# A change to a kernel

A Trainium2 kernel in raw Bass. Each change is traced through the code before it is run; then its result is given, and at the end why.

## The inputs

From the reference program:

~~~python
D_MODEL = 1024
BATCH = 1
SEQ = 256
DEPTH = 2
CTX_LEN = 256
GRID_W = 64
MLA_H = 6
Q_RANK = 256
KV_RANK = 128
NOPE_D = 64
ROPE_D = 32
V_D = 64
QK_D = NOPE_D + ROPE_D
ROPE_BASE = 10000.0
ML_H = 4
ML_D = 96
ML_W = ML_H * ML_D
ML_CONV = 3
ML_CHUNK = 64
NA_H = 4
NA_D = 64
NA_W = NA_H * NA_D
WIN_R = 8
WIN_C = 16
MLA_W = MLA_H * V_D
D_MIX = MLA_W + ML_W + NA_W
SPLIT_SIZES = (Q_RANK, KV_RANK, ROPE_D, ML_W, ML_W, 4 * ML_H, NA_W, NA_W, NA_W)
N_IN = Q_RANK + KV_RANK + ROPE_D + 2 * ML_W + 4 * ML_H + 3 * NA_W
N_EXPERTS = 16
N_GROUPS = 4
EXPERTS_PER_GROUP = N_EXPERTS // N_GROUPS
TOP_K = 2
D_FF_EXPERT = 256
Q_BLOCK = 128
EPS = 1e-6
kernel_name = "hybrid_mla_mlstm_natten_moe_dit"
~~~

The reference program's inputs, by name, type and shape:

~~~text
x: float32 [1, 256, 1024]
c: float32 [1, 1024]
ctx: float32 [1, 256, 1024]
c_ctx: float32 [1024]
w_mod: float32 [2, 1024, 6144]
b_mod: float32 [2, 6144]
norm1_g: float32 [2, 1024]
norm2_g: float32 [2, 1024]
w_in: float32 [2, 1024, 1968]
w_out: float32 [2, 1024, 1024]
mla_qnorm_g: float32 [2, 256]
mla_w_uq: float32 [2, 256, 576]
mla_kvnorm_g: float32 [2, 128]
mla_w_ukv: float32 [2, 128, 768]
mla_q_g: float32 [2, 96]
mla_k_g: float32 [2, 96]
ml_conv_w: float32 [2, 3, 384]
ml_conv_b: float32 [2, 384]
ml_w_q: float32 [2, 4, 96, 96]
ml_w_k: float32 [2, 4, 96, 96]
ml_w_v: float32 [2, 4, 96, 96]
ml_gate_b: float32 [2, 16]
ml_norm_g: float32 [2, 384]
ml_skip: float32 [2, 384]
na_q_g: float32 [2, 64]
na_k_g: float32 [2, 64]
na_rpb: float32 [2, 4, 15, 31]
router_w: float32 [1024, 16]
router_b: float32 [16]
moe_w1: float32 [2, 16, 1024, 256]
moe_w3: float32 [2, 16, 1024, 256]
moe_w2: float32 [2, 16, 256, 1024]
~~~

## The kernel

This version passes the check below. Parts that the changes do not touch are left out, as marked.

~~~python
from contextlib import ExitStack
import numpy as np
import concourse.bass as bass
from concourse import mybir
F32 = mybir.dt.float32
U32 = mybir.dt.uint32
ALU = mybir.AluOpType
ACT = mybir.ActivationFunctionType
AX = mybir.AxisListType
P = 128
D = 1024
KD = D // P
DEPTH = 2
L = 256
T = 4
TOK = T * P
EPS = 1e-6
Q_RANK, KV_RANK, ROPE_D, NOPE_D, V_D = 256, 128, 32, 64, 64
QK_D = NOPE_D + ROPE_D
# ... lines 20 to 25 stand in the diff
WIN_R, WIN_C = 8, 16
# ... lines 27 to 30 left out
OFF_Z = OFF_U + ML_W
OFF_G = OFF_Z + ML_W
# ... lines 33 to 59 left out
def rounds(l):
    if l < DEPTH - 1:
        return [(e,) for e in range(N_E)]
    return [(e, e + N_E // 2) for e in range(N_E // 2)]
# ... lines 64 to 93 left out
def weight_pieces():
    out = []
    out += [("modk", 0, i) for i in range(MOD_FIRST)]
# ... lines 97 to 103 stand in the diff
    return [("mod", l, i) for i in range(MOD_FIRST, MODS)] + [("mod", l + 1, i) for i in range(MOD_FIRST)
# ... lines 105 to 111 left out
def spread(steps, fill):
    out, done = [], 0
# ... lines 114 to 139 left out
def make_schedule():
    s = []
    for l in range(DEPTH):
        tq = tiles_q(l)
        sq = sorted({t // 2 for t in tq})
        if l == 0:
# ... lines 146 to 148 left out
            for i in range(1, MOD_FIRST):
# ... lines 150 to 164 stand in the diff
        s += [("mgrid", l, 0, 0), ("mgrid", l, 0, 1), ("mst", l, 0), ("mmul", l, 0, 0)]
        for h in range(ML_H):
# ... lines 167 to 169 left out
            s += [late[h], ("mev", l, h, 0)] + ([("mhn", l, h - 1)] if h else [])
# ... lines 171 to 173 left out
            s += [("mev", l, h, 1), ("mln", l, h), turn(late[h])]
        late = late[ML_H:]
        n = MLN_MODS[l]
# ... lines 177 to 183 stand in the diff
            prep += ([("cT", l, t)] if now else []) + ([("uqn", l, t - 1)] if last else [])
            prep += ([("uqk", l, t)] if now else []) + ([("qkT", l, t - 1)] if last else [])
            prep += [("uqs", l, t)] if now else []
        late = late[n:]
        fill = [[p] + ([turn(late[i - 1])] if i else []) for i, p in enumerate(late)]
        if fill:
            fill.append([turn(late[-1])])
# ... lines 191 to 229 left out
def build(nc, a):
# ... lines 231 to 234 left out
    home, before, last_in = [], [], {}
# ... lines 236 to 248 left out
    def add(key, piece=None):
# ... lines 250 to 252 left out
    for st in schedule:
# ... lines 254 to 272 left out
        elif k in ("gT", "cols", "iota"):
# ... lines 274 to 300 left out
        elif k == "nT":
            add(st)
        elif k in ("S", "ET"):
# ... lines 304 to 306 left out
        elif k == "gbc":
            add(st + (0,))
# ... lines 309 to 315 stand in the diff
        elif k == "xT":
# ... lines 317 to 340 left out
    with ctx:
        def sb(name, cols, parts=P):
            return ctx.enter_context(nc.sbuf_tensor(name, [parts, cols], F32))
        def sem(name):
            return ctx.enter_context(nc.semaphore(name))
        bank = [ctx.enter_context(nc.psum_tensor(f"bank{i}", [P, 512], F32)) for i in range(8)]
        def view(reg, off, *shape, parts=P):
            n = int(np.prod(shape))
            ap = reg[0:parts, off:off + n]
            if len(shape) == 2:
                return ap.rearrange("p (a b) -> p a b", a=shape[0])
            if len(shape) == 3:
                return ap.rearrange("p (a b c) -> p a b c", a=shape[0], b=shape[1])
            return ap
        X = sb("X", T * D)
        Xv = view(X, 0, T, D)
        WORK = sb("WORK", 4096)
        XS = view(WORK, 0, T, D)
        H = sb("H", 4608)
# ... lines 360 to 375 stand in the diff
        QTM = [view(M, 1536 + 576 * i, MLA_H, QK_D) for i in (0, 1)]
        KTM = [view(M, 2688 + 576 * i, MLA_H, QK_D) for i in (0, 1)]
        QT = view(M, 3840, MLA_H, TOK, parts=QK_D)
        KT = view(M, 6912, MLA_H, TOK, parts=QK_D)
        VV = PRv[:, :, 0:MLA_H * V_D].rearrange("p t (h e) -> p t h e", h=MLA_H)
        XG = [view(M, 1024 * i, D) for i in (0, 1, 2)]
        OH = [view(M, 3072 + 64 * k, T * N_E) for k in (0, 1)]
        PICK = view(M, 3328, T * N_E)
        PROD = view(M, 3392, T * N_E)
        ASSIGN = view(M, 3456, T * N_E)
        TABS = view(M, 3520, N_E, 4)
# ... lines 387 to 399 left out
        NKT = view(N_R, 1024, 2, TOK)
        BIAS = view(N_R, 2048, 2, NA_H, L)
        RINGW = sb("RINGW", SLOTS * 4096)
        W2R = sb("W2R", 2 * 2048)
# ... lines 404 to 418 left out
        COLS = sb("COLS", 3 * P)
# ... lines 420 to 428 left out
        SEAT = sb("SEAT", DIRECT * 2 * T)
        ROPE = sb("ROPE", 2 * 2 * ROPE_D + 16 + 8 * T)
# ... lines 431 to 433 left out
        BC = sb("BC", 2 * 352 + 16)
        GEMC = sb("GEMC", 4 * T * ML_H)
        GC = view(GEMC, 0, 4, T, ML_H)
        ST = sb("ST", 256)
# ... lines 438 to 443 stand in the diff
        LASTC = sb("LASTC", 16)
# ... lines 445 to 447 left out
        PAIRU = IDX[:, 2 * T + N_E:2 * T + 2 * N_E]
# ... lines 449 to 455 stand in the diff
        bc_nk = lambda l: BC[:, 352 * l + 256:352 * l + 320]
# ... lines 457 to 461 left out
        h2_rows = nc.dram_tensor("h2_rows", [TOK, D], F32, kind="Internal").ap()
        slots = [nc.dram_tensor(f"slots_{l}", [CAP * N_E, 4], F32, kind="Internal").ap() for l in range(DEPTH)]
        pairs = nc.dram_tensor("pairs", [2 * TOK, D], F32, kind="Internal").ap()
# ... lines 465 to 467 left out
        modk_used = sem("modk_used")
        w2_loaded = [sem(f"w2_loaded_{i}") for i in range(6)]
# ... lines 470 to 475 stand in the diff
        bias_loaded = [sem(f"bias_loaded_{l}") for l in range(DEPTH)]
# ... lines 477 to 496 left out
        uc_ready = sem("uc_ready")
# ... lines 498 to 501 left out
        hn_ready = sem("hn_ready")
# ... lines 503 to 521 left out
        mlt_ready = sem("mlt_ready")
# ... lines 523 to 539 left out
        def bank_of(key):
            return bank[job_at[key] % RING]
        def full_of(key):
            n = job_at[key]
            return full[n % RING], n // RING + 1
        def free_of(key):
            n = job_at[key]
            return free[n % RING], n // RING + 1
        def slot(p):
            h = home[piece_at[p]]
            return WORK[:, :] if h == SLOTS else M[:, 0:4096] if h > SLOTS else RINGW[:, 4096 * h:4096 * (h + 1)]
# ... lines 551 to 572 left out
        norm_n, mv_n, conv_n, mqk_n = order("norm"), order("mv"), order("conv"), order("mqk")
# ... lines 574 to 612 left out
            return ST[:, 240 + 4 * (h % 2):244 + 4 * (h % 2)]
# ... lines 614 to 620 stand in the diff
        def exps(u):
# ... lines 622 to 638 left out
        def rstd_width(s):
# ... lines 640 to 642 left out
                return len(tiles_q(s[1]))
# ... lines 644 to 655 stand in the diff
        W2B = [W2R[:, 0:2048], W2R[:, 2048:4096], PR[:, 0:2048], PR[:, 2048:4096], N_R[:, 2048:4096], X[:, 0:2048]]
        w2_home, w2_user, used, user = {}, {}, [0] * 6, [None] * 6
        for l in range(DEPTH):
            for n, e in enumerate(e for es in rounds(l) for e in es):
# ... lines 660 to 665 left out
        def _(sp):
            def load_mod(p, done):
                c = 512 * p[2]
                sp.dma_start(slot(p).rearrange("p (k n) -> p k n", k=KD),
                             a["w_mod"][p[1]].rearrange("(k p) n -> p k n", p=P)[:, :, c:c + 512]).then_inc(done, 16)
# ... lines 671 to 674 left out
            def dense_weights(l):
# ... lines 676 to 678 left out
                with sp.If(over > 0):
                    sp.wait_ge(*full_of(("y", l, len(rounds(l)) - 1, 1)))
                    with sp.Fori(0, N_E) as e:
                        sp.wait_ge(dn[l]["acc"], e * nt + 1)
                        w13 = RINGW[:, 0:4096].rearrange("p (k n) -> p k n", k=KD)
                        w2 = RINGW[:, 4096:6144].rearrange("p (k n) -> p k n", k=2)
# ... lines 685 to 689 left out
                        sp.dma_start(w2, a["moe_w2"][l][e].rearrange("(k p) n -> p k n", p=P)).then_inc(
# ... lines 691 to 700 left out
            for i, p in enumerate(pieces):
                if p[0] == "w_u" and p[1]:
                    dense_weights(p[1] - 1)
                if p[0] == "w_z":
                    if p[1]:
# ... lines 706 to 713 stand in the diff
                if i == 0:
# ... lines 715 to 732 left out
                dst, k, l = slot(p), p[0], p[1]
                done = slot_loaded[home[i]]
                w_in = a["w_in"][l].rearrange("(k p) n -> p k n", p=P)
                if k == "modk":
                    sp.dma_start(dst.rearrange("p (k n) -> p k n", k=2),
                                 a["w_mod"][l].rearrange("(k p) n -> p k n", p=P)[:, 2 * p[2]:2 * p[2] + 2, 0:4 * 512]
                                 ).then_inc(done, 16)
                elif k == "mod":
                    load_mod(p, done)
                elif k in ("w_u", "w_z", "w_A", "w_B", "w_C"):
# ... lines 743 to 757 stand in the diff
                        done, 16)
                    sp.dma_start(dst[:, KD * FF:2 * KD * FF],
                                 a["moe_w3"][l, e].rearrange("(p k) f -> p (k f)", p=P)).then_inc(done, 16)
                    for e in w2_after(l, e) if p != ("w13", DEPTH - 1, 0) else []:
                        if w2_user[(l, e)] and w2_user[(l, e)][0] == l:
                            sp.wait_ge(*full_of(last_job_of_piece[("w2",) + w2_user[(l, e)]]))
# ... lines 764 to 777 left out
        def _(pool):
            step = [0]
            def link(ins):
                step[0] += 1
                ins.then_inc(pool_step, 1)
                pool.wait_ge(pool_step, step[0])
# ... lines 784 to 791 left out
            for l in range(DEPTH):
                for dst, name in ((bc_qg(l), "mla_q_g"), (bc_kg(l), "mla_k_g"), (bc_nq(l), "na_q_g"),
                                  (bc_nk(l), "na_k_g"), (bc_gb(l), "ml_gate_b")):
                    pool.dma_start(dst, a[name][l].partition_broadcast(P)).then_inc(params_loaded, 16)
# ... lines 796 to 836 left out
            for s in schedule:
# ... lines 838 to 841 left out
                    pool.tensor_tensor(r[:, 0:w], m[:, 0:w], POOL_HALF[:, 0:w], ALU.pow).then_inc(rstd_ready, 1)
# ... lines 843 to 848 stand in the diff
                    load_bias(l)
                elif k == "mgrid":
                    _, _, h, d = s
                    sign = 1 if d == 0 else -1
                    for i, t in enumerate(tiles_q(l)[::2]):
# ... lines 854 to 891 left out
        def _(act):
            step = [0]
            def link(ins):
                step[0] += 1
                ins.then_inc(act_step, 1)
                act.wait_ge(act_step, step[0])
# ... lines 898 to 901 left out
            def pack(r0, r1, c, n, src):
                act.dma_start(PACK[r0:r1, c:c + n], src).then_inc(pack_loaded, 16)
            for l in range(DEPTH):
                r = 64 * l
                pack(r, r + 48, 0, P, a["b_mod"][l].rearrange("(r p) -> r p", p=P))
                pack(r + 48, r + 56, 0, P, a["norm1_g"][l].rearrange("(r p) -> r p", p=P))
                pack(r + 56, r + 64, 0, P, a["norm2_g"][l].rearrange("(r p) -> r p", p=P))
                pack(16 + 3 * l, 18 + 3 * l, P, P, a["mla_qnorm_g"][l].rearrange("(r p) -> r p", p=P))
# ... lines 910 to 917 stand in the diff
                k, l = s[0], layer_of(s)
                if k == "mod":
# ... lines 920 to 923 left out
                    act.activation(MROW[n % 2], bank_of(s)[:, :], ACT.Copy).then_inc(free_of(s)[0], 1)
# ... lines 925 to 934 left out
                elif k == "hT" and s[4] % 2:
# ... lines 936 to 938 left out
                    for i in (0, 1):
                        kk = 2 * kp + i
                        ins = act.activation(HT[:, kk, st * L:(st + 1) * L], bank_of(s)[:, i * L:(i + 1) * L],
                                             ACT.Identity, scale=AMv[l][:, w - 1, kk, st:st + 1],
                                             bias=MODv[l][:, 24 * (w - 1) + kk, st:st + 1])
# ... lines 944 to 950 stand in the diff
                    act.activation(PRv[:, s[3], c:c + n], bank_of(s)[:, 0:n], ACT.Copy).then_inc(free_of(s)[0], 1)
# ... lines 952 to 958 stand in the diff
                    fa = GEM[:, 0:2, :]
                    link(act.activation(fa, fa, ACT.Exp, scale=-1.0))
                    act.activation(fa, fa, ACT.Ln, bias=1.0).then_inc(lf_ready, 1)
                    act.wait_ge(em_in, l + 1)
                    act.activation(GEM[:, 2:4, :], GEM[:, 2:4, :], ACT.Exp, scale=-1.0).then_inc(em_ready, 1)
                elif k == "mv" and s[2] % 2:
                    act.wait_ge(*full_of(s))
                    act.activation(MV[:, s[2], :, 0:ML_D],
                                   bank_of(s)[:, 0:ML_W].rearrange("p (h e) -> p h e", h=ML_H),
                                   ACT.Copy).then_inc(free_of(s)[0], 1)
                elif k == "conv":
                    act.wait_ge(conv_acc, conv_n[s])
                    act.activation(conv_tmp(s), UC[:, s[2], :], ACT.Tanh).then_inc(conv_tanh, 1)
                elif k == "mqk":
# ... lines 973 to 976 left out
                    act.activation(MK[:, s[2], :], bank_of(key)[0:ML_D, :], ACT.Copy,
                                   scale=ML_D ** -0.5).then_inc(free_of(key)[0], 1)
                elif k == "mgrid":
                    _, _, h, d = s
                    mu = bank_of(s)
# ... lines 982 to 988 stand in the diff
                            ins = act.activation(grid(l, h, d, j, t0, t1), mu[:, t0 * P:t1 * P], ACT.Exp,
# ... lines 990 to 1005 left out
                elif k == "cnorm":
                    t = s[2]
                    m = ssq_cols(s)
                    act.wait_ge(*free_of(("pP", l, "A", t)))
# ... lines 1010 to 1018 left out
                elif k == "uqk":
# ... lines 1020 to 1024 left out
                    if isq:
                        for i in (0, 1):
                            key = s + ("q", i)
                            act.wait_ge(*full_of(key))
                            act.activation(QTM[t % 2][:, 3 * i:3 * i + 3, :],
                                           bank_of(key)[:, 0:288].rearrange("p (h e) -> p h e", h=3),
                                           ACT.Copy).then_inc(free_of(key)[0], 1)
# ... lines 1032 to 1038 left out
                    act.activation(VV[:, t, 3:6, :], kvv[:, :, NOPE_D:], ACT.Copy).then_inc(free_of(key)[0], 1)
# ... lines 1040 to 1047 left out
                elif k == "nT":
# ... lines 1049 to 1053 left out
                    act.activation(NKT[:, :, t * P:(t + 1) * P], bk[:, 2:4, :], ACT.Copy).then_inc(free_of(s)[0], 1)
                elif k == "qkT":
                    for key in qkT_jobs(s):
                        if key[3] == "k":
                            act.wait_ge(*full_of(key))
                            hh = 3 * key[4]
                            act.activation(KT[:, hh:hh + 3, s[2] * P:(s[2] + 1) * P],
                                           bank_of(key)[0:QK_D, 0:384].rearrange("p (h t) -> p h t", h=3),
                                           ACT.Copy).then_inc(free_of(key)[0], 1)
                elif k == "S":
# ... lines 1064 to 1068 left out
                        act.wait_ge(pv_done, pv_at[("mpv", l, ML_H - 1, 1)])
# ... lines 1070 to 1076 stand in the diff
                    u = UNIT_AT[s[1:]]
# ... lines 1078 to 1082 left out
                    act.activation(turned(u)[:, 0:nkt, :].rearrange("p a b -> p (a b)"),
                                   bank_of(s)[:, 0:nkt * P], ACT.Copy).then_inc(free_of(s)[0], 1)
                elif k == "router":
                    act.wait_ge(*full_of(s))
                    act.activation(RROW[:, 0:L], bank_of(s)[0:N_E, 0:L], ACT.Tanh, scale=0.5).then_inc(
                        free_of(s)[0], 1)
                elif k == "gbc":
                    for i in (0, 1):
                        act.wait_ge(*full_of(s + (i,)))
                        act.activation(GB[:, s[3], 512 * i:512 * i + 512], bank_of(s + (i,))[:, :],
                                       ACT.Copy).then_inc(free_of(s + (i,))[0], 1)
                elif k == "gbc2":
                    act.wait_ge(resid_ready, resid_at[("wo", l, tiles_q(l)[-1])])
                    for st in sorted({t // 2 for t in tiles_q(l)}):
                        for i in (0, 1):
                            key = s + (st, i)
                            act.wait_ge(*full_of(key))
                            act.activation(GB[:, st, 512 * i:512 * i + 512], bank_of(key)[:, :],
                                           ACT.Copy).then_inc(free_of(key)[0], 1)
                elif k == "h2T":
                    _, _, t, n = s
                    act.wait_ge(*full_of(s))
                    act.activation(h2_row(l, t).rearrange("p (k j) -> p j k", k=KD)[:, 64 * n:64 * n + 64, :],
                                   bank_of(s)[:, :].rearrange("p (j k) -> p j k", k=KD), ACT.Copy).then_inc(
# ... lines 1107 to 1111 left out
                elif k == "xT":
# ... lines 1113 to 1116 left out
                    act.activation(XGT[n % 2][:, 4:8, :].rearrange("p k t -> p (k t)"), bank_of(s + (1,))[:, :],
                                   ACT.Copy).then_inc(free_of(s + (1,))[0], 1)
                elif k == "ab":
# ... lines 1120 to 1123 left out
                    act.activation(TH[n % 2], bank_of(s)[:, 0:FF], ACT.Tanh, scale=0.5).then_inc(moe_tanh, 1)
                elif k == "yT":
# ... lines 1126 to 1130 left out
                    act.activation(HIDT[n % 2].rearrange("p k t -> p (k t)"), bank_of(key)[:, 0:FF],
                                   ACT.Copy).then_inc(free_of(key)[0], 1)
                elif k == "y":
# ... lines 1134 to 1138 left out
                    if s[2] < DIRECT:
                        act.wait_ge(index_ready, l + 1)
                        act.activation(YO[n % 2][:, 512:1024], bank_of(key)[:, :], ACT.Copy,
                                       scale=TABS[:, s[2], 1:2]).then_inc(free_of(key)[0], 1)
                    else:
                        act.activation(YO[n % 2][:, 512:1024], bank_of(key)[:, :], ACT.Copy).then_inc(
# ... lines 1145 to 1155 left out
                elif k == "dense":
                    nt = len(tiles_q(l))
                    over = act.value_load(OVER[0:1, :])
                    with act.If(over > 0):
                        with act.Fori(0, N_E) as e:
                            for i in range(nt):
                                act.wait_ge(dn[l]["ab"], e * nt + (i + 1))
                                act.activation(TH[0], bank[0][:, 0:FF], ACT.Tanh, scale=0.5).then_inc(
# ... lines 1164 to 1166 left out
        def _(pe):
# ... lines 1168 to 1171 left out
            def flip(out, in_):
                k = in_.shape[0]
                return pe.transpose(out, in_, IDENT[0:k, 0:k])
# ... lines 1175 to 1181 left out
            flip(bank[7][:, 0:16], CIN[0:16, :]).then_inc(cond_full, 1)
            pe.wait_ge(csilu_ready, 2)
            for s in schedule:
                k, l = s[0], layer_of(s)
                tq = tiles_q(l)
                c0 = 0 if l < DEPTH - 1 else L
# ... lines 1188 to 1226 left out
                elif k == "hT":
# ... lines 1228 to 1230 left out
                    for i in (0, 1):
                        for tt in (0, 1):
                            kk = 2 * kp + i
# ... lines 1234 to 1236 left out
                elif k in ("pu", "pz"):
# ... lines 1238 to 1240 left out
                    if k == "pu" and s[2] == 0:
                        for st in (0, 1):
                            for kp in range(4):
                                pe.wait_ge(*free_of(("hT", l, 1, st, kp)))
# ... lines 1245 to 1251 stand in the diff
                    _, _, w, t = s
# ... lines 1253 to 1255 left out
                    wv = slot(("w_" + w, l))[:, 0:KD * n].rearrange("p (k n) -> p k n", k=KD)
                    c, nn = p_cols(s)
                    off = c - CHUNK[w][2]
                    for kk in range(KD):
# ... lines 1260 to 1269 left out
                elif k == "cols":
                    open_bank(s)
                    pe.wait_ge(rows_ready, l + 1)
                    for q in range(4):
                        for t in range(T):
                            o = (q * T + t) * ML_H
                            ins = flip(bank_of(s)[:, o:o + ML_H], GEM[:, q, t * P:(t + 1) * P])
                    ins.then_inc(full_of(s)[0], 1)
                elif k == "mv":
                    t = s[2]
# ... lines 1280 to 1302 stand in the diff
                    pe.wait_ge(*free_of(("mqk", l, h, "k")))
                    for j in range(T):
                        q0 = c0 if j < 2 else L
# ... lines 1306 to 1319 left out
                elif k == "mpv":
# ... lines 1321 to 1327 left out
                    for t in tq:
                        js = [j for j in range(T) if allowed(d, t, j)]
                        for j in js:
                            ins = pe.matmul(acc[:, t * 97:t * 97 + 97], grid(l, h, d, j, t, t + 1),
# ... lines 1332 to 1342 stand in the diff
                    open_bank(s)
                    pe.wait_ge(cn_ready, cn_n[("cnorm", l, t)])
                    for c in range(0 if t in tq else 2, 3):
                        ins = flip(bank_of(s)[:, c * P:(c + 1) * P], PRv[:, t, c * P:(c + 1) * P])
# ... lines 1347 to 1373 left out
                elif k == "nT":
                    t = s[2]
                    open_bank(s)
                    pe.wait_ge(na_ready, nan_n[("nan", l, t)])
# ... lines 1378 to 1380 left out
                elif k == "S":
# ... lines 1382 to 1384 left out
                    if h == 0 and t == tq[0]:
                        for tt in range(T):
# ... lines 1387 to 1389 left out
                            else:
                                pe.wait_ge(*free_of(("nT", l, tt)))
                    if b == 0:
                        q, kk = QT[:, h, t * P:(t + 1) * P], KT[:, h, 0:nk]
                    else:
                        r = (h % 2) * NA_D
                        q = NQT[r:r + NA_D, h // 2, t * P:(t + 1) * P]
                        kk = NKT[r:r + NA_D, h // 2, 0:nk]
                    pe.matmul(bank_of(s)[:, 0:nk], q, kk, start=True, stop=True).then_inc(full_of(s)[0], 1)
# ... lines 1399 to 1407 left out
                elif k == "PV":
# ... lines 1409 to 1414 left out
                    for i in range(nkt):
                        for j, w in ((0, u - 1), (1, u)):
                            hh = h - 1 + j
# ... lines 1418 to 1441 left out
                        ins.then_inc(full_of(key)[0], 1)
# ... lines 1443 to 1461 stand in the diff
                    open_bank(s)
                    for kp in range(4):
                        pe.wait_ge(*free_of(("hT", l, 2, st, kp)))
                    for kk in range(KD):
                        ins = pe.matmul(bank_of(s)[0:N_E, 0:L], RW[:, kk, :], HT[:, kk, st * L:(st + 1) * L],
                                        start=kk == 0, stop=kk == KD - 1)
# ... lines 1468 to 1563 left out
                elif k == "dense":
# ... lines 1565 to 1567 left out
                    with pe.If(over > 0):
# ... lines 1569 to 1572 left out
                        w2 = RINGW[:, 4096:6144].rearrange("p (k n) -> p k n", k=2)
# ... lines 1574 to 1594 left out
        def _(dve):
            step = [0]
            def link(ins):
                step[0] += 1
                ins.then_inc(dve_step, 1)
                dve.wait_ge(dve_step, step[0])
# ... lines 1601 to 1607 left out
            dve.tensor_copy(COLS[:, :], bank[6][:, 0:3 * P]).then_inc(cols_ready, 1)
# ... lines 1609 to 1615 stand in the diff
                return m[:, 0:w], r[:, 0:w]
# ... lines 1617 to 1620 left out
            for s in schedule:
                k, l = s[0], layer_of(s)
                tq = tiles_q(l)
                c0 = 0 if l < DEPTH - 1 else L
                if k == "modT":
# ... lines 1626 to 1628 left out
                    parts = bank_of(s)[:, :].rearrange("p (c g m) -> p c m g", c=4, g=4)[:, :, 0:2, :]
# ... lines 1630 to 1642 left out
                elif k == "norm":
# ... lines 1644 to 1647 left out
                    dve.tensor_scalar(mm, m[:, 0:1], 1.0 / D, EPS, ALU.mult, ALU.add).then_inc(mean_ready, 1)
                    dve.wait_ge(rstd_ready, rstd_at[s])
                    dve.tensor_scalar(XS[:, t, :], Xv[:, t, :], rr, None, ALU.mult).then_inc(xs_ready, 1)
                elif k == "hT" and s[4] % 2 == 0:
# ... lines 1652 to 1654 left out
                    for i in (0, 1):
                        kk = 2 * kp + i
                        ins = dve.tensor_scalar(HT[:, kk, st * L:(st + 1) * L], bank_of(s)[:, i * L:(i + 1) * L],
                                                AMv[l][:, w - 1, kk, st:st + 1], MODv[l][:, 24 * (w - 1) + kk, st:st + 1],
                                                ALU.mult, ALU.add)
# ... lines 1660 to 1666 stand in the diff
                    dve.tensor_copy(PRv[:, s[3], c:c + n], bank_of(s)[:, 0:n]).then_inc(free_of(s)[0], 1)
# ... lines 1668 to 1674 stand in the diff
                        dve.wait_ge(params_loaded, 16 * PARAM_DMAS)
# ... lines 1676 to 1680 left out
                    for t in range(T):
                        dve.wait_ge(*free_of(("pP", l, "B", t)))
# ... lines 1683 to 1685 left out
                elif k == "gT":
# ... lines 1687 to 1689 left out
                    r0 = (t // 2) * L + (1 - t % 2) * P
                    dve.tensor_copy(ROW[:, 0:2, t * P:(t + 1) * P], bk[:, 0:2, :])
                    dve.tensor_copy(ROW[:, 2:4, r0:r0 + P], bk[:, 2:4, ::-1]).then_inc(free_of(s)[0], 1)
# ... lines 1693 to 1731 left out
                elif k == "mv" and s[2] % 2 == 0:
                    dve.wait_ge(*full_of(s))
                    dve.tensor_copy(MV[:, s[2], :, 0:ML_D],
                                    bank_of(s)[:, 0:ML_W].rearrange("p (h e) -> p h e", h=ML_H)).then_inc(
                        free_of(s)[0], 1)
                elif k == "conv":
# ... lines 1738 to 1744 stand in the diff
                    link(dve.scalar_tensor_tensor(o2[:, :, 1:L], u2[:, :, 0:L - 1], w0, o2[:, :, 1:L], ALU.mult,
                                                  ALU.add))
                    dve.scalar_tensor_tensor(o2[:, :, 0:L - 1], u2[:, :, 1:L], w2, o2[:, :, 0:L - 1], ALU.mult,
                                             ALU.add).then_inc(conv_acc, 1)
                    dve.wait_ge(conv_tanh, conv_n[s])
                    dve.wait_ge(conv_acc, conv_n[s])
                    dve.scalar_tensor_tensor(UC[:, h, :], conv_tmp(s), 1.0, UC[:, h, :], ALU.add,
                                             ALU.mult).then_inc(uc_ready, 1)
                elif k == "mqk":
                    h = s[2]
                    key = s + ("q",)
# ... lines 1756 to 1762 stand in the diff
                    n = grid_n[key]
# ... lines 1764 to 1817 left out
                elif k == "mhn":
# ... lines 1819 to 1823 left out
                    for i in range(nt):
                        x_ = HS[:, tq[0] + i, h * ML_D:(h + 1) * ML_D]
                        ins = dve.tensor_scalar(x_, x_, less_mean(h)[:, i:i + 1], r[:, i:i + 1], ALU.add, ALU.mult)
                    ins.then_inc(hn_ready, 1)
                elif k == "mlT":
# ... lines 1829 to 1840 stand in the diff
                    mm, rr = rstd(s, 0)
# ... lines 1842 to 1917 left out
                elif k == "qkT":
                    for key in qkT_jobs(s):
                        if key[3] == "q":
                            dve.wait_ge(*full_of(key))
                            hh = 3 * key[4]
# ... lines 1923 to 1925 left out
                elif k == "nan":
                    t = s[2]
                    isq = t in tq
                    dve.wait_ge(*free_of(("pP", l, "B", t)))
                    dve.wait_ge(*free_of(("pP", l, "C", t)))
# ... lines 1931 to 2210 left out
~~~

## The check

Each version is built for the chip and then run in the instruction-level simulator with its race detector on. The run must end, and the outputs must be finite and agree with the reference within bounds. A version can fail by a data race, a semaphore race, a deadlock, NaN or inf, wrong values, a read of memory that it has not written, or a refusal by the build. The simulator fills memory that was never written with NaN and refuses most reads of bytes that still belong to an earlier tile.

## Change 1, to the kernel above

~~~diff
--- before.py
+++ after.py
@@ -20,6 +20,10 @@
 MLA_H = 6
 ML_H, ML_D = 4, 96
 ML_W = ML_H * ML_D
+ML_C = ML_W // 128
+BLOCKS = [(0, 0), (1, 0), (1, 1), (2, 1), (2, 2), (3, 2)]
+def blocks_of(h):
+    return [(i, c) for i, (hh, c) in enumerate(BLOCKS) if hh == h]
 NA_H, NA_D = 4, 64
 NA_W = NA_H * NA_D
 GRID = 64
@@ -97,7 +101,7 @@
     for l in range(DEPTH):
         out += [("w_u", l), ("w_B", l), ("w_A", l), ("w_C", l), ("w_z", l)]
         out += late_mods(l)
-        out += [("wo_mla", l), ("wo_ml", l), ("wo_na", l)]
+        out += [("wo_a", l), ("wo_b", l)]
         out += [("w13", l, e) for es in rounds(l) for e in es]
     return out
 def late_mods(l):
@@ -150,15 +154,15 @@
                 s += [("mod", l, i), ("modT", l, i - 1)]
             s += [("modT", l, MOD_FIRST - 1), ("modfin", l, 1)]
         s += [("hT", l, 1, st, kp) for st in (0, 1) for kp in range(4)]
-        s += [("pu", l, h) for h in range(ML_H)]
+        s += [("pu", l, c) for c in range(ML_C)]
         s += [("pP", l, "B", t) for t in range(T)] + [("gates", l)]
         s += [("pP", l, "A", 0)] + [("gT", l, t) for t in range(T)] + [("pP", l, "A", 1), ("rows", l)]
         s += [("pP", l, "A", 2), ("cnorm", l, 0), ("pP", l, "A", 3), ("cnorm", l, 1), ("pP", l, "C", 0)]
         s += [("conv", l, 0), ("pP", l, "C", 1), ("cnorm", l, 2), ("cnorm", l, 3), ("conv", l, 1)]
         s += [("pP", l, "C", 2), ("nan", l, 0), ("nan", l, 1), ("conv", l, 2)]
-        s += [("pP", l, "C", 3), ("cols", l), ("nan", l, 2), ("conv", l, 3)] + ([("iota", l)] if l == 0 else [])
+        s += [("pP", l, "C", 3), ("cols", l), ("nan", l, 2)] + ([("iota", l)] if l == 0 else [])
         s += [("mv", l, t) for t in range(T)] + [("pz", l, 0), ("nan", l, 3), ("pz", l, 1)]
-        s += [("mqk", l, 0), ("nT", l, 0), ("pz", l, 2), ("mqk", l, 1), ("nT", l, 1), ("pz", l, 3)]
+        s += [("mqk", l, 0), ("nT", l, 0), ("pz", l, 2), ("mqk", l, 1), ("nT", l, 1)]
         s += [("mqk", l, 2), ("nT", l, 2), ("mqk", l, 3), ("nT", l, 3)]
         late = late_mods(l)
         turn = lambda m: ("modT",) + m[1:]
@@ -177,7 +181,7 @@
         s += [late[0], ("mln2", l, ML_H - 1), ("mhn", l, ML_H - 1)]
         for i in range(1, n):
             s += [late[i], turn(late[i - 1])]
-        s += [turn(late[n - 1])] + [("mlT", l, h) for h in range(ML_H)]
+        s += [turn(late[n - 1])] + [("mlT", l, c) for c in range(ML_C)]
         prep = []
         for t in range(T + 1):
             now, last = t < T, t > 0
@@ -309,7 +313,7 @@
             add(st + (1,))
         elif k == "wo":
             add(st)
-            for p in ("wo_mla", "wo_ml", "wo_na"):
+            for p in ("wo_a", "wo_b"):
                 last_job_of_piece[(p, l)] = st
         elif k in ("router", "rT", "h2T", "pfx"):
             add(st)
@@ -360,16 +364,16 @@
         HT = view(H, 0, KD, TOK)
         MLAT = view(H, 0, 3, TOK)
         HS = view(H, 0, T, ML_W)
-        MLT = view(H, 1536, ML_H, TOK, parts=ML_D)
+        MLT = view(H, 1536, ML_C, TOK)
         NAT = view(H, 3584, 2, TOK)
         NAT_ = view(H, 3584, 2 * TOK)
         PR = sb("PROJ", T * PW)
         PRv = view(PR, 0, T, PW)
         M = sb("BRANCH", 9984)
-        UT = view(M, 0, ML_H, TOK, parts=ML_D)
-        MQ = UT
-        ZS = view(M, 2048, ML_H, TOK, parts=ML_D)
-        UC = view(M, 4096, ML_H, TOK, parts=ML_D)
+        UT = view(M, 0, ML_C, TOK)
+        MQ = view(M, 0, ML_H, TOK, parts=ML_D)
+        ZS = view(M, 2048, ML_C, TOK)
+        UC = view(M, 4096, ML_C, TOK)
         MK = view(M, 6144, ML_H, TOK, parts=ML_D)
         MV = view(M, 8192, T, ML_H, 97)
         CT = view(M, 0, 3, TOK)
@@ -438,6 +442,7 @@
         PAD = sb("PAD", 128, 56)
         RWT = sb("RWT", KD * N_E)
         RW = view(RWT, 0, KD, N_E)
+        WVT = sb("WVT", 6 * ML_D)
         GATE = sb("GATE", T * N_E)
         GATEv = view(GATE, 0, T, N_E)
         RT = sb("RT", 448)
@@ -449,7 +454,7 @@
         OVER = IDX[:, 2 * T + 2 * N_E:2 * T + 2 * N_E + 1]
         assert nc.sbuf_bytes_remaining >= 0
         c2 = lambda r: COLS[:, P + r:P + r + 1]
-        c96 = lambda r, n=1: COLS[0:ML_D, 2 * P + r:2 * P + r + n]
+        c3 = lambda r, n=1: COLS[:, 2 * P + r:2 * P + r + n]
         bc_qg = lambda l: BC[:, 352 * l:352 * l + 96]
         bc_kg = lambda l: BC[:, 352 * l + 96:352 * l + 192]
         bc_nq = lambda l: BC[:, 352 * l + 192:352 * l + 256]
@@ -470,6 +475,7 @@
         pack_loaded = sem("pack_loaded")
         params_loaded = sem("params_loaded")
         small_loaded = sem("small_loaded")
+        small_zero = sem("small_zero")
         x_loaded = sem("x_loaded")
         pad_loaded = sem("pad_loaded")
         rows_stored = sem("rows_stored")
@@ -614,7 +620,7 @@
         def h2_row(l, t):
             return XS[:, t, :] if l < DEPTH - 1 else XG[t - 2]
         def conv_tmp(s):
-            return WORK[0:ML_D, 512 * (s[2] % 2):512 * (s[2] % 2) + TOK]
+            return WORK[:, 512 * (s[2] % 2):512 * (s[2] % 2) + TOK]
         def ssq_cols(s):
             o = 176 + 2 * (ssq_at[s] % 4)
             return ST[:, o:o + 2]
@@ -644,12 +650,12 @@
             if s[0] == "cnorm":
                 return 2
             return 12 if s[0] == "uqk" else 8
-        SMALL_PARTS = 5
+        SMALL_PARTS = 3 * len(BLOCKS) + 2
         def small_views(l):
             s = W2R
-            wq = s[0:ML_D, 0:384].rearrange("p (h e) -> p h e", h=ML_H)
-            wk = s[0:ML_D, 384:768].rearrange("p (h e) -> p h e", h=ML_H)
-            wv = s[0:ML_D, 768:1152].rearrange("p (h e) -> p h e", h=ML_H)
+            wq = s[:, 0:576].rearrange("p (b e) -> p b e", b=6)
+            wk = s[:, 576:1152].rearrange("p (b e) -> p b e", b=6)
+            wv = WVT[:, :].rearrange("p (b e) -> p b e", b=6)
             uq = s[:, 1152:2304].rearrange("p (k n) -> p k n", k=2)
             ukv = s[:, 2304:3072]
             return wq, wk, wv, uq, ukv
@@ -706,8 +712,12 @@
                         for e in (N_E - 2, N_E - 1):
                             sp.wait_ge(*full_of(last_job_of_piece[("w2", p[1] - 1, e)]))
                     wq, wk, wv, uq, ukv = small_views(p[1])
+                    sp.wait_ge(small_zero, p[1] + 1)
                     for w, name in ((wq, "ml_w_q"), (wk, "ml_w_k"), (wv, "ml_w_v")):
-                        sp.dma_start(w, a[name][p[1]].rearrange("h d e -> d h e")).then_inc(small_loaded, 16)
+                        rows = a[name][p[1]].rearrange("h d e -> (h d) e")
+                        for i, (h, c) in enumerate(BLOCKS):
+                            r0, r1 = max(ML_D * h, P * c), min(ML_D * (h + 1), P * (c + 1))
+                            sp.dma_start(w[r0 - P * c:r1 - P * c, i, :], rows[r0:r1, :]).then_inc(small_loaded, 16)
                     sp.dma_start(uq, a["mla_w_uq"][p[1]].rearrange("(k p) n -> p k n", p=P)).then_inc(
                         small_loaded, 16)
                     sp.dma_start(ukv, a["mla_w_ukv"][p[1]]).then_inc(small_loaded, 16)
@@ -743,15 +753,10 @@
                     c, n = {"w_u": (OFF_U, ML_W), "w_z": (OFF_Z, ML_W)}.get(k) or CHUNK[k[-1]][:2]
                     sp.dma_start(dst[:, 0:KD * n].rearrange("p (k n) -> p k n", k=KD),
                                  w_in[:, :, c:c + n]).then_inc(done, 16)
-                elif k == "wo_mla":
-                    sp.dma_start(dst[:, 0:3 * D].rearrange("p (k n) -> p k n", k=3),
-                                 a["w_out"][l][0:384, :].rearrange("(k p) n -> p k n", p=P)).then_inc(done, 16)
-                elif k == "wo_ml":
-                    sp.dma_start(dst[0:ML_D, :].rearrange("p (k n) -> p k n", k=ML_H),
-                                 a["w_out"][l][384:768, :].rearrange("(k p) n -> p k n", p=ML_D)).then_inc(done, 16)
-                elif k == "wo_na":
-                    sp.dma_start(dst[:, 0:2 * D].rearrange("p (k n) -> p k n", k=2),
-                                 a["w_out"][l][768:1024, :].rearrange("(k p) n -> p k n", p=P)).then_inc(done, 16)
+                elif k in ("wo_a", "wo_b"):
+                    r = 512 * (k == "wo_b")
+                    sp.dma_start(dst.rearrange("p (k n) -> p k n", k=4),
+                                 a["w_out"][l][r:r + 512, :].rearrange("(k p) n -> p k n", p=P)).then_inc(done, 16)
                 else:
                     e = p[2]
                     sp.dma_start(dst[:, 0:KD * FF], a["moe_w1"][l, e].rearrange("(p k) f -> p (k f)", p=P)).then_inc(
@@ -843,6 +848,11 @@
                 k, l = s[0], layer_of(s)
                 if k == "gates":
                     if l == 0:
+                        link(pool.memset(WVT[:, :], 0.0))
+                    else:
+                        pool.wait_ge(*full_of(("y", l - 1, len(rounds(l - 1)) - 1, 1)))
+                    pool.memset(W2R[:, 0:1152], 0.0).then_inc(small_zero, 1)
+                    if l == 0:
                         prepare_dram()
                     if l:
                         pool.wait_ge(nmax_ready, max(UNIT_AT[u] for u in UNITS if u[1] == l - 1) + 1)
@@ -910,8 +920,8 @@
                 pack(18 + 3 * l, 19 + 3 * l, P, P, a["mla_kvnorm_g"][l:l + 1, :])
                 q = 24 * l
                 for o, name in ((0, "ml_norm_g"), (4, "ml_skip"), (8, "ml_conv_b")):
-                    pack(q + o, q + o + 4, 2 * P, ML_D, a[name][l].rearrange("(r p) -> r p", p=ML_D))
-                pack(q + 12, q + 24, 2 * P, ML_D, a["ml_conv_w"][l].rearrange("k (r p) -> (k r) p", p=ML_D))
+                    pack(q + o, q + o + ML_C, 2 * P, P, a[name][l].rearrange("(r p) -> r p", p=P))
+                pack(q + 12, q + 12 + 3 * ML_C, 2 * P, P, a["ml_conv_w"][l].rearrange("k (r p) -> (k r) p", p=P))
             act.wait_ge(cond_full, 1)
             act.activation(RT[:, 128:144], bank[7][:, 0:16], ACT.Tanh, scale=0.5).then_inc(csilu_ready, 1)
             for s in schedule:
@@ -944,7 +954,7 @@
                     ins.then_inc(free_of(s)[0], 1)
                 elif k == "pu" and s[2] % 2:
                     act.wait_ge(*full_of(s))
-                    act.activation(UT[:, s[2], :], bank_of(s)[0:ML_D, :], ACT.Copy).then_inc(free_of(s)[0], 1)
+                    act.activation(UT[:, s[2], :], bank_of(s)[:, :], ACT.Copy).then_inc(free_of(s)[0], 1)
                 elif k == "pP" and s[3] % 2:
                     act.wait_ge(*full_of(s))
                     c, n = p_cols(s)
@@ -952,7 +962,7 @@
                 elif k == "pz":
                     act.wait_ge(*full_of(s))
                     c0 = 0 if l < DEPTH - 1 else L
-                    act.activation(ZS[:, s[2], c0:TOK], bank_of(s)[0:ML_D, c0:TOK], ACT.Tanh, scale=0.5).then_inc(
+                    act.activation(ZS[:, s[2], c0:TOK], bank_of(s)[:, c0:TOK], ACT.Tanh, scale=0.5).then_inc(
                         zs_tanh, 1)
                 elif k == "rows":
                     act.wait_ge(lfa_ready, l + 1)
@@ -982,7 +992,7 @@
                     act.wait_ge(*full_of(s))
                     if grid_n[s] > 3:
                         act.wait_ge(pv_done, mpv_before(s))
-                    act.wait_ge(uc_ready, conv_n[("conv", l, ML_H - 1)])
+                    act.wait_ge(uc_ready, conv_n[("conv", l, ML_C - 1)])
                     act.wait_ge(gc_ready, l + 1)
                     for j in [j for j in range(T) if j in tiles_q(l)] + [j for j in range(T) if j not in tiles_q(l)]:
                         for t0, t1 in runs(l, d, j, True):
@@ -1070,7 +1080,7 @@
                     if u >= 4:
                         act.wait_ge(*full_of(("ET",) + UNITS[u - 4]))
                     if b == 1:
-                        act.wait_ge(*full_of(("mlT", l, ML_H - 1)))
+                        act.wait_ge(*full_of(("mlT", l, ML_C - 1)))
                     act.activation(exps(u)[:, 0:nk], bank_of(s)[:, 0:nk], ACT.Exp, bias=neg_max(u),
                                    accum_out=exp_sums(u, 1)).then_inc(free_of(s)[0], 1)
                 elif k == "ET" and (s[1] == 1 or s[4] % 2):
@@ -1245,7 +1255,7 @@
                     w = slot(piece)[:, 0:KD * ML_W].rearrange("p (k n) -> p k n", k=KD)
                     b0 = 0 if k == "pu" else c0
                     for kk in range(KD):
-                        ins = pe.matmul(bank_of(s)[0:ML_D, b0:TOK], w[:, kk, s[2] * ML_D:(s[2] + 1) * ML_D],
+                        ins = pe.matmul(bank_of(s)[:, b0:TOK], w[:, kk, s[2] * P:(s[2] + 1) * P],
                                         HT[:, kk, b0:TOK], start=kk == 0, stop=kk == KD - 1)
                     ins.then_inc(full_of(s)[0], 1)
                 elif k == "pP":
@@ -1280,23 +1290,30 @@
                     open_bank(s)
                     pe.wait_ge(small_loaded, 16 * SMALL_PARTS * (l + 1))
                     if t == 0:
-                        for h in range(ML_H):
-                            pe.wait_ge(*free_of(("pu", l, h)))
+                        for c in range(ML_C):
+                            pe.wait_ge(*free_of(("pu", l, c)))
                     wv = small_views(l)[2]
                     for h in range(ML_H):
-                        ins = pe.matmul(bank_of(s)[:, h * ML_D:(h + 1) * ML_D], UT[:, h, t * P:(t + 1) * P],
-                                        wv[:, h, :], start=True, stop=True)
+                        bl = blocks_of(h)
+                        for i, c in bl:
+                            ins = pe.matmul(bank_of(s)[:, h * ML_D:(h + 1) * ML_D], UT[:, c, t * P:(t + 1) * P],
+                                            wv[:, i, :], start=i == bl[0][0], stop=i == bl[-1][0])
                     ins.then_inc(full_of(s)[0], 1)
                 elif k == "mqk":
                     h = s[2]
                     wq, wk = small_views(l)[0:2]
-                    pe.wait_ge(uc_ready, conv_n[("conv", l, h)])
+                    bl = blocks_of(h)
+                    pe.wait_ge(uc_ready, conv_n[("conv", l, bl[-1][1])])
                     open_bank(s + ("q",))
-                    pe.matmul(bank_of(s + ("q",))[0:ML_D, c0:TOK], wq[:, h, :], UC[:, h, c0:TOK], start=True,
-                              stop=True).then_inc(full_of(s + ("q",))[0], 1)
+                    for i, c in bl:
+                        ins = pe.matmul(bank_of(s + ("q",))[0:ML_D, c0:TOK], wq[:, i, :], UC[:, c, c0:TOK],
+                                        start=i == bl[0][0], stop=i == bl[-1][0])
+                    ins.then_inc(full_of(s + ("q",))[0], 1)
                     open_bank(s + ("k",))
-                    pe.matmul(bank_of(s + ("k",))[0:ML_D, :], wk[:, h, :], UC[:, h, :], start=True,
-                              stop=True).then_inc(full_of(s + ("k",))[0], 1)
+                    for i, c in bl:
+                        ins = pe.matmul(bank_of(s + ("k",))[0:ML_D, :], wk[:, i, :], UC[:, c, :],
+                                        start=i == bl[0][0], stop=i == bl[-1][0])
+                    ins.then_inc(full_of(s + ("k",))[0], 1)
                 elif k == "mst":
                     h = s[2]
                     pe.wait_ge(*free_of(("mqk", l, h, "q")))
@@ -1332,11 +1349,11 @@
                                             MV[:, j, h, :], start=j == js[0], stop=j == js[-1])
                     ins.then_inc(pv_done, 1)
                 elif k == "mlT":
-                    h = s[2]
+                    c = s[2]
                     open_bank(s)
-                    pe.wait_ge(hn_ready, ML_H * l + h + 1)
+                    pe.wait_ge(hn_ready, ML_H * l + c + 2)
                     for t in tq:
-                        ins = flip(bank_of(s)[0:ML_D, t * P:(t + 1) * P], HS[:, t, h * ML_D:(h + 1) * ML_D])
+                        ins = flip(bank_of(s)[:, t * P:(t + 1) * P], HS[:, t, c * P:(c + 1) * P])
                     ins.then_inc(full_of(s)[0], 1)
                 elif k == "cT":
                     t = s[2]
@@ -1443,19 +1460,17 @@
                 elif k == "wo":
                     t, n = s[2:]
                     if (t, n) == (tq[0], 0):
-                        for p in ("wo_mla", "wo_ml", "wo_na"):
+                        for p in ("wo_a", "wo_b"):
                             pe.wait_ge(*loaded((p, l)))
-                        pe.wait_ge(mlt_ready, ML_H * (l + 1))
+                        pe.wait_ge(mlt_ready, ML_C * (l + 1))
                         pe.wait_ge(acc_free, acc_at[[u for u in acc_jobs if u[0] == "OM" and u[2] == l][-1]] + 1)
-                    wm = slot(("wo_mla", l))[:, 0:3 * D].rearrange("p (k n) -> p k n", k=3)
-                    wl = slot(("wo_ml", l))[0:ML_D, :].rearrange("p (k n) -> p k n", k=ML_H)
-                    wn = slot(("wo_na", l))[:, 0:2 * D].rearrange("p (k n) -> p k n", k=2)
-                    terms = [(MLAT, wm, i) for i in range(3)] + [(MLT, wl, i) for i in range(4)] + [
-                        (NAT, wn, i) for i in range(2)]
+                    wa, wb = [slot((p, l)).rearrange("p (k n) -> p k n", k=4) for p in ("wo_a", "wo_b")]
+                    terms = [(MLAT, i) for i in range(3)] + [(MLT, i) for i in range(ML_C)] + [(NAT, i) for i in range(2)]
                     open_bank(s)
-                    for i, (m, w, c) in enumerate(terms):
+                    for i, (m, c) in enumerate(terms):
                         ins = pe.matmul(bank_of(s)[:, :], m[:, c, t * P:(t + 1) * P],
-                                        w[:, c, 512 * n:512 * n + 512], start=i == 0, stop=i == len(terms) - 1)
+                                        (wa, wb)[i // 4][:, i % 4, 512 * n:512 * n + 512], start=i == 0,
+                                        stop=i == len(terms) - 1)
                     ins.then_inc(full_of(s)[0], 1)
                 elif k == "router":
                     st = s[2]
@@ -1609,7 +1624,7 @@
             dve.wait_ge(cols_ready, 1)
             for l in range(DEPTH):
                 q = 2 * P + 24 * l
-                link(dve.tensor_scalar(COLS[0:ML_D, q + 8:q + 24], COLS[0:ML_D, q + 8:q + 24], 0.5, None, ALU.mult))
+                link(dve.tensor_scalar(COLS[:, q + 8:q + 24], COLS[:, q + 8:q + 24], 0.5, None, ALU.mult))
             def rstd(s, n):
                 w = rstd_width(s)
                 m, r = stat(rstd_at[s])
@@ -1660,7 +1675,7 @@
                     ins.then_inc(free_of(s)[0], 1)
                 elif k == "pu" and s[2] % 2 == 0:
                     dve.wait_ge(*full_of(s))
-                    dve.tensor_copy(UT[:, s[2], :], bank_of(s)[0:ML_D, :]).then_inc(free_of(s)[0], 1)
+                    dve.tensor_copy(UT[:, s[2], :], bank_of(s)[:, :]).then_inc(free_of(s)[0], 1)
                 elif k == "pP" and s[3] % 2 == 0:
                     dve.wait_ge(*full_of(s))
                     c, n = p_cols(s)
@@ -1668,7 +1683,7 @@
                 elif k == "pz":
                     dve.wait_ge(zs_tanh, pz_n[s])
                     dve.scalar_tensor_tensor(ZS[:, s[2], c0:TOK], ZS[:, s[2], c0:TOK], 1.0,
-                                             bank_of(s)[0:ML_D, c0:TOK], ALU.add, ALU.mult).then_inc(
+                                             bank_of(s)[:, c0:TOK], ALU.add, ALU.mult).then_inc(
                         free_of(s)[0], 1)
                 elif k == "gates":
                     if l == 0:
@@ -1738,7 +1753,7 @@
                     h = s[2]
                     dve.wait_ge(*free_of(("pu", l, h)))
                     q = 24 * l
-                    b, w0, w1, w2 = (c96(q + 8 + h), c96(q + 12 + h), c96(q + 16 + h), c96(q + 20 + h))
+                    b, w0, w1, w2 = [c3(q + o + h) for o in (8, 12, 12 + ML_C, 12 + 2 * ML_C)]
                     u2 = UT[:, h, :].rearrange("p (s t) -> p s t", s=2)
                     o2 = UC[:, h, :].rearrange("p (s t) -> p s t", s=2)
                     link(dve.tensor_scalar(UC[:, h, :], UT[:, h, :], w1, b, ALU.mult, ALU.add))
@@ -1756,7 +1771,8 @@
                     dve.wait_ge(*full_of(key))
                     dve.tensor_copy(MQ[:, h, c0:TOK], bank_of(key)[0:ML_D, c0:TOK]).then_inc(free_of(key)[0], 1)
                     dve.wait_ge(*full_of(s + ("k",)))
-                    link(dve.tensor_scalar(UC[:, h, :], UC[:, h, :], c96(24 * l + 4 + h), None, ALU.mult))
+                    if h:
+                        link(dve.tensor_scalar(UC[:, h - 1, :], UC[:, h - 1, :], c3(24 * l + 3 + h), None, ALU.mult))
                 elif k == "mmul":
                     _, _, h, d = s
                     key = ("mgrid", l, h, d)
@@ -1829,12 +1845,12 @@
                     h = s[2]
                     dve.wait_ge(*full_of(s))
                     o = MLT[:, h, c0:TOK]
-                    link(dve.scalar_tensor_tensor(o, bank_of(s)[0:ML_D, c0:TOK], c96(24 * l + h),
+                    link(dve.scalar_tensor_tensor(o, bank_of(s)[:, c0:TOK], c3(24 * l + h),
                                                   UC[:, h, c0:TOK], ALU.mult, ALU.add))
                     tick(dve, free_of(s)[0])
                     dve.scalar_tensor_tensor(o, o, 0.5, ZS[:, h, c0:TOK], ALU.mult, ALU.mult).then_inc(mlt_ready, 1)
-                    if h == ML_H - 1:
-                        dve.wait_ge(mlt_ready, ML_H * (l + 1))
+                    if h == ML_C - 1:
+                        dve.wait_ge(mlt_ready, ML_C * (l + 1))
                 elif k == "cnorm":
                     t = s[2]
                     m = ssq_cols(s)
~~~

### Trace

1. The diff in order.
   - Constants: `ML_C` = 3, `BLOCKS` and `blocks_of`.
   - Pieces: `wo_a`, `wo_b` replace three `wo_*`.
   - Schedule: three `pu`, `conv`, `pz`, `mlT` per layer.
   - Views: `UT`, `ZS`, `UC`, `MLT` become [128, 3, 512]; `MQ` stays [96, 4, 512]. New `WVT` has 576 columns.
   - `c96` becomes `c3`. New semaphore `small_zero`. `conv_tmp` has 128 partitions.
   - Small weights: six blocks each, `SMALL_PARTS` = 20, Pool memsets, new DMAs. `w_out` loads in two halves.
   - `PACK` rows for the mLSTM parameters.
   - ACT, PE and DVE bodies of `pu`, `pz`, `mv`, `mqk`, `mlT`, `wo`, `conv`, with their wait counts.

2. Does `BLOCKS` cover every head row once? Head 0 has rows 0..95, block 0 in chunk 0. Head 1 has 96..191: block 1 on partitions 96..127 of chunk 0, block 2 on 0..63 of chunk 1. Head 2 has 192..287: block 3 on 64..127 of chunk 1, block 4 on 0..31 of chunk 2. Head 3 has 288..383: block 5 on 32..127. The formulas for `r0` and `r1` give these: for h=1, c=0 max(96,0)=96 and min(192,128)=128. Each destination steps partitions through dim 0 only, as the Trainium skill on SBUF demands.

3. What fills the rest of each block? PE reads `wv[:, i, :]` over 128 partitions, so partitions outside a block must be zero. `pool.memset(W2R[:, 0:1152], 0.0)` covers `wq` (0..575) and `wk` (576..1151); the memset of `WVT` covers `wv`. `uq` starts at 1152 and is clear of it. `WVT` is zeroed once; layer 1 overwrites the same sub-blocks, so the zeros remain.

4. Is memset before DMA ordered? The `WVT` memset is linked, so Pool waits for its completion; the W2R memset then increments `small_zero`. SP runs `sp.wait_ge(small_zero, p[1] + 1)`: 1, then 2. Pool increments once per `gates`, so the values match.

5. Can the layer 1 memset hit live weights? Pool waits `full_of(("y", l - 1, len(rounds(l - 1)) - 1, 1))`, the last y job of layer 0. The Trainium skill on TensorE says matmuls complete in program order, so earlier w2 readers are finished. On SP, w2 loads of layer 1 follow `w_z`, which waits for this memset. For `WVT`, SP at layer 1 waits for the last two w2 jobs, later on PE than every layer 0 `mv`.

6. Does `small_zero` close a cycle? SP waits for it before `w_z`. Pieces `w_u`, `w_B`, `w_A`, `w_C` come earlier, and `gates` stands in the schedule after `pP B`. Pool's added wait needs layer 0's y, whose weights are queued before `w_z` of layer 1. Nothing shown before `gates` needs `w_z` or a later piece. No cycle.

7. Does `SMALL_PARTS` count right? 3 names × 6 blocks + `uq` + `ukv` = 20 DMAs, each +16: 320 after layer 0, 640 after layer 1. PE waits `16 * SMALL_PARTS * (l + 1)`, the full sum, so no partial count can satisfy it.

8. `MQ` overlays `UT`. DVE writes `MQ[:, h]` at columns 512h after the q job of head h is full. PE has by then passed all `mv` reads of UT. For conv readers, head 0 waits chunk 0, head 1 chunk 1, head 2 chunk 2, through `bl[-1][1]`; head 3 writes columns 1536..2047, which no UT chunk holds. `ZS` ends at 3584, `UC` spans 4096..5631, so nothing new overlaps `MK` at 6144.

9. Is UC scaled while PE still needs it unscaled? Chunk 0 serves heads 0 and 1. DVE scales chunk h − 1 in `mqk` h, after `full_of(s + ("k",))`. h=1 scales chunk 0 after head 1's k; h=2 chunk 1 after head 2; h=3 chunk 2 after head 3. At h=0 nothing is scaled. Skip column 24l + 3 + h equals 24l + 4 + (h − 1). Both last readers are always finished, the q matmul being earlier on PE.

10. Accumulation groups. In `mv`, head 1 runs block 1 with start, block 2 with stop, in columns 96..191 of the bank. The Trainium skill on PSUM says start clears bits over the bank, not data. Head 0 is complete before head 1 starts and groups do not interleave, so no partial sum is lost. `mqk` uses separate jobs for q and k.

11. `PACK` rows. Each of norm_g, skip and conv_b now fills 3 rows of 4, and conv_w fills 9 rows of 12. Are rows q+3, q+7, q+11 and q+21..q+23 then NaN in the transpose? Their fill is in left-out lines. The passing version already copies all of `bank[6][:, 0:3 * P]` although its parameter DMAs gave the third block 48 rows of 96 columns; the rest of that block had to be initialised for the whole-bank read. Its exact extent is not printed. Columns read: conv_w `(k r)` has k stride 384 = 3 × 128, so w0, w1, w2 sit at 12, 15, 18 + h, as `c3` reads them. The DMA count for `pack_loaded` is unchanged.

12. `mlT` chunk c transposes HS columns 128c..128c+127. Chunk 0 needs heads 0 and 1: wait 4l + 2. Chunk 1 needs head 2: 4l + 3. Chunk 2 needs head 3: 4l + 4. The expression `ML_H * l + c + 2` gives these. Output is [128, 128] into a bank of 512 columns. MLT spans H columns 1536..3071, beside HS below and NAT at 3584. `mlt_ready` gains 3 per layer; both printed waits use `ML_C * (l + 1)`.

13. `wo`: rows are 384 MLA, 384 mLSTM, 256 neighbourhood, thus 8 chunks of 128. Terms number 3 + 3 + 2 = 8; i=3 takes `wa` chunk 3, rows 384..511, MLT chunk 0; i=4 takes `wb` chunk 0, rows 512..639, MLT chunk 1; i=7 takes rows 896..1023. The slot holds 4 × 1024 columns exactly. PE waits for both pieces.

14. `conv`, `pu`, `pz`: three chunks, 128 rows, and `conv_n` is made by `order`. ACT's grid wait uses chunk `ML_C - 1`, the last conv. `conv_tmp` keeps its columns; chunk 2 reuses chunk 0's half with chunk 1 between, in the same DVE and ACT sequence. The newly touched partitions 96..127 lie in columns whose other visible users either span all partitions, so their ordering covers them, or, like `QT` and `MQ`, do not reach partitions 96..127.

15. Space grows by 576 × 4 = 2304 bytes per partition; `PW` and `SLOTS` are not printed, so no total can be formed. Slot assignment after the removal of one piece lies in left-out lines.

16. Weighing: no printed line fails. The riskiest new access is the DVE scaling of a UC chunk that two heads share, closed by `dve.wait_ge(*full_of(s + ("k",)))` with index h − 1. Second is the Pool memset of W2R, closed by the y wait and `small_zero`. Residual risk sits in the space total and in unseen lines on piece homes and `PACK` fill. The forecast is a pass.

Verdict before the run: it passes the check (chance of passing: 84 in 100).

### Result

The version failed with a data race.

~~~text
RaceCondition: Single-core race (core 0)
WRITE(RINGW) without proper synchronization with prior op READ(RINGW) which is PE instruction #133, but this WRITE is only synchronized with PE instructions through #108. The current op is SDMA packets on HWDGE queue of SP (qSPDynamicHW) engines 0,1,2,3,4,5,6,7,8,9,10,11,12,13,14,15 (#30 on engine 0).
Prior Instruction I-2598 :  PE Matmult wait:S[slot_loaded_2]>=32 out=[dt.float32@bank4_set:[[512, 128], [1, 272]]] in=[dt.float32@RINGW_set+8192:[[12288, 128], [1, 272]], dt.float32@H_set+384:[[4608, 128], [1, 128]]] start_tensor_calc=True stop_tensor_calc=False tile_size=(128, 128) tile_position=(0, 0) 
Current Instruction I-90 :  SP DMACopy wait:S[modk_used]>=3 out=[dt.float32@RINGW_set+8192:[[12288, 128], [384, 8], [1, 384]]] in=[dt.float32@in_w_in_set+800:[[1968, 128], [251904, 8], [1, 384]]] queue=qSPDynamicHW mode=Copy oob_is_err=True cce_op=AluOpType.bypass single_packet=False ant_dge_precooked=True  update:S[slot_loaded_2]+=16
~~~

## Trying a fix

The current op writes w_in from column 800, 416 + 384, so it is layer 0's `w_z` load. The prior op reads 272 columns of slot 2 for token tile 3, likely `pP` B, PE #133; the write is ordered only through #108. The change's `for i, (h, c) in enumerate(BLOCKS):` reuses the piece loop's `i`, leaving 5 where `w_z` is likely 8, after four `modk`, then `w_u`, `w_B`, `w_A`, `w_C`. Index 5 is `w_B`, whose slot was likely freed by the third `modk`: hence the DMA's wait `modk_used` >= 3. `home[i]` is read through the same index, here likely still slot 2, but probably another one in layer 1. The repair must keep the piece index. Renaming the inner variable restores wait and `home[i]` together. The other printed new loops overwrite no index used later.

~~~diff
--- before.py
+++ after.py
@@ -716,7 +716,7 @@
                     for w, name in ((wq, "ml_w_q"), (wk, "ml_w_k"), (wv, "ml_w_v")):
                         rows = a[name][p[1]].rearrange("h d e -> (h d) e")
-                        for i, (h, c) in enumerate(BLOCKS):
+                        for b, (h, c) in enumerate(BLOCKS):
                             r0, r1 = max(ML_D * h, P * c), min(ML_D * (h + 1), P * (c + 1))
-                            sp.dma_start(w[r0 - P * c:r1 - P * c, i, :], rows[r0:r1, :]).then_inc(small_loaded, 16)
+                            sp.dma_start(w[r0 - P * c:r1 - P * c, b, :], rows[r0:r1, :]).then_inc(small_loaded, 16)
                     sp.dma_start(uq, a["mla_w_uq"][p[1]].rearrange("(k p) n -> p k n", p=P)).then_inc(
                         small_loaded, 16)
~~~

With `b` as the block index, `i` still names `w_z` when its reuse wait and `slot_loaded[home[i]]` are chosen, in both layers. The same six blocks are loaded, and all counts and the space total stay. What remains is a fault hidden behind this early race: the fill of `PACK`, the shared chunks of `UC`, or the later memset of W2R. The printed waits cover the latter two, so a pass is likely. Chance of passing: 88 in 100.

The patched version passed the check.

The pass confirms that the rebound `i` caused the reported race, and the check found no second fault behind it; the patched version was not run on a chip. The patch cures the fault and gives up no overlap and no part of the change. Piece number 8, the four `modk` pieces and another home in layer 1 were inferences that touch left-out lines, marked as such; the run does not prove them singly. The home in layer 0 is settled by the message, whose DMA writes at column 8192 of RINGW. No printed line needs further mending.

## Why change 1 failed

A Python `for` rebinds its name in the enclosing function, so the inner index outlives its loop. Before the change nothing printed between the head of the piece loop and `home[i]` rebound `i`, and the slot's reuse wait, likely chosen by `i`, held back the load. The fault is real on a chip too: weights may be overwritten while the matmul has yet to read them. Whether the damage would show in a given chip run was not tried.

The trace in hindsight. Step 2 recounted `BLOCKS` and step 7 the DMA count, but no step asked what `for i, (h, c) in enumerate(BLOCKS):` does to the `i` of the enclosing loop. The printed code shows both the outer `for i, p in enumerate(pieces):` and the later use `home[i]`, with the `w_z` branch between them; after the inner loop `i` is 5 at the `w_z` of both layers, and these are two different pieces, so 5 cannot be the number of both. That alone shows that `home[i]` is looked up by the wrong piece in at least one layer. At layer 0 four `w_*` pieces and more than one `modk` piece come first, since each `modk` piece loads two of the eight row blocks, so `w_z` is not piece 5 there. In the reported DMA the home happens to be the same: it writes at column 8192, which is slot 2, and increments `slot_loaded_2`, so its completion semaphore is right and the missing wait is the fault.

Step 6 checked only the added waits for a cycle, and did not ask whether the slot protection of `w_z` was unchanged. Step 15 looked to unseen lines for slot risk, though the printed rebinding was the risk. Step 16's "no printed line fails" does not hold for the same reason. Step 3's zero fill, step 7's totals of 320 and 640, and step 12's head counts stand on recount, and the patched version keeps all three.

To carry over. When a change adds a loop inside a long builder loop, compare its index names with the enclosing loop's and find each later use in the same pass; here the rebound `i` indexes `home[i]` and, it appears, the wait that guards the slot.
